# A change to a kernel

A Trainium2 kernel in raw Bass. Each change is traced through the code before it is run; then its result is given, and at the end why.

## The inputs

From the reference program:

~~~python
D_MODEL = 1024
BATCH = 1
SEQ = 128
DEPTH = 2
DEC_BATCH = 1
DEC_SEQ = 128
PAST_LEN = 128
GRID_W = 64
HEAD_DIM = 64
ROPE_THETA = 10000.0
ROPE_FREQS = HEAD_DIM // 4
Q_BLOCK = 128
RMS_EPS = 1e-6
N_EVEN = (DEPTH + 1) // 2
N_ODD = DEPTH // 2
A_Q_HEADS = 8
A_KV_HEADS = 2
A_GROUP = A_Q_HEADS // A_KV_HEADS
B_HEADS = 4
B_V_DIM = 2 * HEAD_DIM
A_Q_W = A_Q_HEADS * HEAD_DIM
A_KV_W = A_KV_HEADS * HEAD_DIM
B_QK_W = B_HEADS * 2 * HEAD_DIM
B_V_W = B_HEADS * B_V_DIM
AB_IN = A_Q_W + 2 * A_KV_W + 2 * B_QK_W + B_V_W
AB_OUT = A_Q_W + B_V_W
AB_SPLITS = (A_Q_W, A_Q_W + A_KV_W, A_Q_W + 2 * A_KV_W, A_Q_W + 2 * A_KV_W + B_QK_W,
             A_Q_W + 2 * A_KV_W + 2 * B_QK_W)
C_HEADS = 16
C_WIDTH = C_HEADS * HEAD_DIM
NA_ROWS = 8
NA_COLS = 16
N_EXPERTS = 16
N_GROUPS = 4
EXPERTS_PER_GROUP = N_EXPERTS // N_GROUPS
TOP_K = 2
D_EXPERT = 1024
kernel_name = 'hybrid_diffusion_prefix_step'
F32 = jnp.float32
~~~

The reference program's inputs, by name, type and shape:

~~~text
x_prompt: float32 [1, 128, 1024]
x_sample: float32 [1, 128, 1024]
cache_a_k: float32 [1, 1, 128, 2, 64]
cache_a_v: float32 [1, 1, 128, 2, 64]
cache_b_k: float32 [1, 1, 128, 4, 2, 64]
cache_b_v: float32 [1, 1, 128, 4, 128]
cache_c_k: float32 [1, 1, 128, 16, 64]
cache_c_v: float32 [1, 1, 128, 16, 64]
c: float32 [1, 1024]
c_ctx: float32 [1024]
w_mod: float32 [2, 1024, 6144]
b_mod: float32 [2, 6144]
norm_mix: float32 [2, 1024]
norm_ffn: float32 [2, 1024]
w_in_ab: float32 [1, 1024, 2304]
w_out_ab: float32 [1, 1024, 1024]
a_q_norm: float32 [1, 64]
a_k_norm: float32 [1, 64]
b_q_norm: float32 [1, 64]
b_k_norm: float32 [1, 64]
lam_q1: float32 [1, 64]
lam_k1: float32 [1, 64]
lam_q2: float32 [1, 64]
lam_k2: float32 [1, 64]
b_subln: float32 [1, 128]
w_in_c: float32 [1, 1024, 3072]
w_out_c: float32 [1, 1024, 1024]
c_q_norm: float32 [1, 64]
c_k_norm: float32 [1, 64]
c_rpb: float32 [1, 16, 15, 31]
w_router: float32 [1024, 16]
b_router: float32 [16]
w_gate: float32 [2, 16, 1024, 1024]
w_up: float32 [2, 16, 1024, 1024]
w_down: float32 [2, 16, 1024, 1024]
~~~

## The kernel

This version passes the check below. Parts that the changes do not touch are left out, as marked.

~~~python
import numpy as np
import concourse.bass as bass
from concourse import mybir
from contextlib import ExitStack
F32 = mybir.dt.float32
I32 = mybir.dt.int32
ALU = mybir.AluOpType
ACT = mybir.ActivationFunctionType
AX = mybir.AxisListType
D = 1024
P = 128
DC = D // P
TT = 2
LAYERS = 2
HD = 64
GRID_W = 64
# ... lines 17 to 21 left out
NE, NG, EG = 16, 4, 4
NA_COLS = 16
# ... lines 24 to 26 left out
SLOTS = 6
CAP = 64
ROUNDS_MAX = TT * P // CAP
PAIRS = NE // 2
# ... lines 31 to 33 left out
OUTSIDE = AHEAD + 2
# ... lines 35 to 38 left out
for _name, _n in (("ident", P), ("mhalf", HD),
                  ("upper", P), ("ones", P), ("iota", CAP), ("selg", 8),
                  ("neg", P), ("low4", 16), ("cos", HD), ("ssin", HD), ("thr", ROUNDS_MAX - 1),
                  ("before", ROUNDS_MAX * NE)):
# ... lines 43 to 46 left out
def constants():
# ... lines 48 to 61 left out
    first = np.clip(col - NA_COLS // 2, 0, GRID_W - NA_COLS)
    inside = (col[None, :] >= first[:, None]) & (col[None, :] < first[:, None] + NA_COLS)
# ... lines 64 to 72 left out
    block("before")[:] = -1.0 - CAP * np.repeat(np.arange(ROUNDS_MAX), NE)[None, :]
# ... lines 74 to 89 left out
FILL = {
    0: {"front": [("in", 0, 1), ("hT", 0, 0), ("in", 1, 1), ("in", 2, 1), ("in", 3, 1)],
        "head": [("mod", 0, 1, 0), ("in", 4, 1), ("mod", 0, 1, 1), ("in", 0, 0), ("mod", 0, 1, 2), ("in", 1, 0)],
        "keys": [("mod", 0, 1, 3), ("in", 2, 0)],
        "scores": [("in", 3, 0)],
        0: [("in", 4, 0), ("modT", 1), ("mod", 0, 2, 0)],
        1: [("T", 0), ("mod", 0, 2, 1), ("mod", 0, 2, 2), ("mod", 0, 2, 3)],
        2: [("modT", 2), ("mod", 1, 0, 0), ("mod", 1, 0, 1)],
        3: [("mod", 1, 0, 2), ("oT", 1), ("mod", 1, 0, 3)],
        4: [("wo", 0, 1), ("nextT", 0)],
        5: [("wo", 1, 1)],
# ... lines 101 to 107 stand in the diff
        "keys": [("in", 0, 0), ("in", 1, 0)],
        "scores": [("in", 2, 0), ("in", 3, 0)],
        0: [("in", 4, 0)],
        1: [("T", 0), ("mod", 1, 2, 0), ("in", 5, 0)],
        2: [("mod", 1, 2, 1)],
        3: [("mod", 1, 2, 2)],
        4: [("wo", 0, 1)],
# ... lines 115 to 121 stand in the diff
    if kind == "mod":
        return []
    if kind == "in":
        return [("qkv", l) + rest]
    if kind == "nextT":
        return [("modT", 1) + rest]
    if kind == "T":
        return [("T", l, rest[0], i) for i in range(2 + K_JOBS[l, rest[0]])]
    if kind == "hT":
        return [("hT", l) + rest + (h,) for h in range(2)]
    if kind == "xT":
        return [("xT", l, h) for h in range(2)]
# ... lines 134 to 140 stand in the diff
def dense_units(l):
    inputs, out = [("in", l, u) for u in range(IN_UNITS[l])], [("out", l, u) for u in range(2)]
    mods = lambda l, g: [("mod", l, g, k) for k in range(4)]
    if l == 0:
        return mods(0, 0) + inputs + mods(0, 1) + mods(0, 2) + mods(1, 0) + out + mods(1, 1)
    scales = mods(1, 2)
# ... lines 147 to 149 left out
def released(l):
    order = [("mod", 0, 0, k) for k in range(4)] if l == 0 else []
    for point in points(l):
        for item in FILL[l].get(point, []):
            if item[0] == "mod":
                order.append(item)
            elif item[0] in ("in", "wo") and item[2] == 0:
                order.append(("in" if item[0] == "in" else "out", l, item[1]))
    return order
EMPTIED_BY = {"vecT": "dve", "bT": "dve", "modT": "dve", "T": "act", "S": "act", "PT": "act",
              "O": "dve", "oT": "act", "wo": "dve", "hk": "act", "rc": "dve", "pos": "dve", "count": "dve"}
# ... lines 161 to 167 left out
def psum_jobs():
    names = [("vecT",), ("bT",)]
    for l in range(LAYERS):
        def add(*items):
            for item in items:
                names.extend(banks_of(l, item))
        add(("hT", 0, 1))
        if l == 0:
            add(("modT", 0))
# ... lines 177 to 192 left out
    def engine(name):
        kind = name[0]
        if kind == "hT":
            return "act" if name[2:4] == (1, 0) else ("act", "dve")[name[4]]
        if kind == "xT":
            return ("act", "dve")[name[2]]
        if kind == "rt":
# ... lines 200 to 205 left out
def build(nc, a):
    ctx = ExitStack()
    with ctx:
        def sb(name, shape, dt=F32):
            return ctx.enter_context(nc.sbuf_tensor(name, shape, dt))
        def sem(name):
            return ctx.enter_context(nc.semaphore(name))
        ring = [sb(f"ring{i}", [P, DC, UC]) for i in range(SLOTS)]
# ... lines 214 to 217 left out
        hT = sb("hT", [P, DC, TT * P])
# ... lines 219 to 227 left out
        cond = sb("cond", [P, DC, 32])
        modc = sb("modc", [P, LAYERS, 4, TT, DC])
# ... lines 230 to 233 left out
        wr = sb("wr", [P, DC, NE])
        br = sb("br", [P, NE])
        rc = sb("rc", [P, NE])
        lg = sb("lg", [P, NE])
# ... lines 238 to 242 left out
        sco = sb("sco", [P, TT, NE])
        sel = sb("sel", [P, TT, NE])
        cmp = sb("cmp", [P, 128])
        cmq = sb("cmq", [P, 128])
        top = sb("top", [P, TT, NE])
        gsum = sb("gsum", [P, TT * NG])
        chosen = sb("chosen", [P, TT, NE])
        gate = sb("gate", [P, TT, NE])
# ... lines 251 to 253 left out
        wr0 = cmq[:, :].rearrange("p (c e) -> p c e", c=DC)
        rounds = sb("rounds", [P, 1], I32)
        slot_of = sb("slot_of", [P, TT, NE])
        SLOT_COLS = ROUNDS_MAX * NE + 2
        slot_t = sb("slot_t", [P, TT, SLOT_COLS])
        gate_t = sb("gate_t", [P, TT, SLOT_COLS])
        bank = [ctx.enter_context(nc.psum_tensor(f"bank{i}", [P, 512], F32)) for i in range(8)]
        sums_bank = bank[0]
# ... lines 262 to 274 left out
        in_gbuf = gbuf[:, :, :].rearrange("p c n -> p (c n)").rearrange("p (c n) -> p c n", c=DC)
# ... lines 276 to 291 left out
        hT_flat = hT[:, :, :].rearrange("p c n -> p (c n)")
# ... lines 293 to 303 left out
        filled = sem("bank_filled")
        emptied = {"act": sem("bank_emptied_act"), "dve": sem("bank_emptied_dve")}
        last_mod = [sem(f"last_first_mod_loaded{r}") for r in range(2)]
        dense_ld = [sem(f"dense_loaded{i}") for i in range(SLOTS)]
        moe_used = [sem(f"moe_used{l}") for l in range(LAYERS)]
        moe_ld = [[sem(f"moe_loaded{l}_{i}") for i in range(SLOTS)] for l in range(LAYERS)]
        last_ld = [[sem(f"last_loaded{l}_{i}") for i in range(len(LAST_PIECES))] for l in range(LAYERS)]
        ahead_ld = [[sem(f"ahead_loaded{l}_{e}") for e in range(2)] for l in range(LAYERS)]
        ld_first, ld_const, ld_vec, ld_gb, ld_small, ld_router = (
            sem(n) for n in ("ld_first_const", "ld_const", "ld_vec", "ld_gate_bias", "ld_small", "ld_router"))
        ld_x = [sem(f"ld_x{t}") for t in range(TT)]
        ld_cache = [sem(f"ld_cache{l}") for l in range(LAYERS)]
        ld_bias = sem("ld_bias")
        turns = sem("turns")
        gbuf_unit_loaded = sem("gbuf_unit_loaded")
        out_kv = [sem(f"out_kv{l}") for l in range(LAYERS)]
        out_y = sem("out_y")
        cleared = sem("cleared")
        sig_ready, cond_ready, lam_dot, lam_exp, lam_ready = (
            sem(n) for n in ("sig_ready", "cond_ready", "lam_dot", "lam_exp", "lam_ready"))
        gate_spread = [sem(f"gate_spread{t}") for t in range(TT)]
        gates_out = sem("gates_out")
        gate_rows = nc.dram_tensor("gate_rows", (LAYERS, TT, D), F32, kind="Internal").ap()
        copies, bias_copied = nc.dram_tensor("bias_copies", (16, 3, 64, 32), F32, kind="Internal").ap(), sem("bias_copied")
# ... lines 328 to 333 stand in the diff
        max_ready, shared, o_ready = (sem(n) for n in ("max_ready", "probs_shared", "o_ready"))
        prompt_scored = sem("prompt_scored")
        router_scaled = sem("router_scaled")
        logit_max, mask_ready, rounds_ready = (sem(n) for n in ("logit_max", "mask_ready", "rounds_ready"))
        dve_step = sem("dve_step")
        M = [{n: sem(f"{n}{l}") for n in (
# ... lines 340 to 351 left out
            powers["norm", l, 1, 1], powers["norm", l, 1, 0] = ss[:, 1:2], ss[:, 0:1]
        jobs = [j for j in psum_jobs() if j]
        number = {name: k for k, (name, _) in enumerate(jobs)}
        engine_of = dict(jobs)
        done_at, seen = {}, {"act": 0, "dve": 0}
        for name, eng in jobs:
# ... lines 358 to 363 stand in the diff
            if j is None:
                after_loop.update(range(k, k + 7))
            else:
                k += 1
        units = ring_units(0) + ring_units(1)
        N0 = len(ring_units(0))
        mods_used = {u: i + 1 for i, u in enumerate(u for l in range(LAYERS) for u in released(l) if u[0] == "mod")}
# ... lines 371 to 373 left out
        for l in range(LAYERS):
            first = list(range(SLOTS)) if l == 0 else [MOE_RING[0][(i - OUTSIDE) % SLOTS] for i in range(SLOTS)]
            mine = ring_units(l)
            assert sorted(mine) == sorted(free_order[l])
            for i, u in enumerate(mine):
                place[u] = first[i] if i < SLOTS else place[free_order[l][i - SLOTS]]
# ... lines 380 to 394 left out
        def fill(name):
            return number[name] + 1
# ... lines 397 to 400 left out
        def read_at(unit):
            if unit[0] == "mod":
                l, group, k = unit[1:]
                return mod_used, mods_used[unit]
            kind, l, u = unit
            return filled, fill({"in": ("qkv", l, u, 0), "out": ("wo", l, u, 0)}[kind])
        def emptied_by(name):
            return emptied[engine_of[name]], done_at[name]
        def last_bank(t, u):
            return bank[2 + 2 * t + u]
        def bank_of(name):
            return bank[1 + (number[name] + SHIFT) % 7]
# ... lines 413 to 428 left out
        def _(sp):
            def load(g):
                u, slot = units[g], dense_slot(g)
                if u[0] == "mod":
                    l, group, k = u[1:]
                    src = a["w_mod"][l].rearrange("(p r) n -> p r n", r=8)[:, 2 * k:2 * k + 2, GC * group:GC * (group + 1)]
# ... lines 435 to 437 left out
            def experts(l):
# ... lines 439 to 486 left out
                sp.wait_ge(filled, fill(("S", l) + turn(l, TURNS - 1) + (1,)))
                load_ahead(0)
                load_kept(0, 3)
                sp.wait_ge(filled, fill(("wo", l, 1, 1)))
                load_ahead(1)
                sp.wait_ge(*emptied_by(("wo", l, 1, 1)))
                load_kept(1, 0)
                if l == 0:
                    sp.wait_ge(filled, fill(("oT", 0, 0)))
                load_kept(1, 3, 0)
                sp.wait_ge(filled, fill(last_value))
# ... lines 498 to 500 left out
                for k in range(free, SLOTS):
                    load_first(k)
                    if k == free + 1:
                        sp.wait_ge(filled, fill(("wo", l, 1, 0)))
                        load_kept(0, 1)
                        sp.wait_ge(*emptied_by(("wo", l, 1, 0)))
                        load_kept(1, 1)
                sp.wait_ge(filled, fill(("hT", l, 1, 0, 1)))
                load_kept(1, 2)
                sp.wait_ge(gates_taken, 3 + l)
                sp.wait_ge(filled, fill(("modT", 1, 1 + l)))
# ... lines 512 to 565 left out
        def _(pool):
# ... lines 567 to 576 left out
            pool.wait_ge(filled, fill(("qkv", 0, 1, 1)))
# ... lines 578 to 600 left out
            def spread_gates(l):
# ... lines 602 to 604 left out
                if l == 1:
                    pool.wait_ge(x_ready, 8)
                    pool.wait_ge(filled, fill(("S", 1) + turn(1, BATCHES - 1) + (1,)))
# ... lines 608 to 611 left out
            for l in range(LAYERS):
                if l == 1:
                    power("norm", 1, 0, 1)
                    power("norm", 1, 0, 0)
                    pool.wait_ge(filled, fill(("qkv", 1, 1, 1)))
# ... lines 617 to 626 left out
                pool.wait_ge(*emptied_by(("qkv", l, IN_UNITS[l] - 1, 0)))
# ... lines 628 to 643 left out
        def _(pe):
            order = iter(range(len(jobs)))
            def bank_free(name):
                k = number[name]
                assert k == next(order), name
                if k >= 7 and k not in after_loop:
                    pe.wait_ge(*emptied_by(jobs[k - 7][0]))
                return bank_of(name)
# ... lines 652 to 656 left out
            def transposes(name, parts):
                b = bank_free(name)
                for i, src in enumerate(parts):
                    ins = pe.transpose(b[:, i * P:(i + 1) * P], src, K("ident"))
                ins.then_inc(filled, 1)
            def mod(l, group, k):
                halves = (l, group, k) == (0, 0, 3)
# ... lines 664 to 669 stand in the diff
                            norm(0, 0, 1)
                            keep_busy(3, bank[5])
                        pe.wait_ge(last_mod[r], 16)
                    for j in range(4):
                        rows, cols = slice(32 * j, 32 * j + 32), w[:, r, :]
                        if 2 * group + j // 2 in (2, 5):
                            out, cols = sums_bank[rows, :], cols[:, UC * j:UC * (j + 1)]
                        else:
                            out = sums_bank[rows, :].rearrange("m (p c) -> m p c", c=4)
# ... lines 679 to 682 left out
            def mod_transposed(l, group):
                pe.wait_ge(mod_emptied, 3 * l + group + 1)
                if (l, group) == (0, 0):
                    keep_busy(1)
                b = bank_free(("modT", l, group))
# ... lines 688 to 690 left out
            def norm(l, kind, t):
                pe.wait_ge(xn_ready, 4 * l + 2 * kind + 2 - t)
                for h in range(2):
                    transposes(("hT", l, kind, t, h), [channels(xn(kind, t), 4 * h + i) for i in range(4)])
                if (l, kind, t) == (1, 1, 0):
                    keep_busy(5)
            def keep_busy(times, where=sums_bank):
                for _ in range(times):
                    pe.matmul(where[:, 0:P], K("ident"), K("ident"), start=True, stop=True)
            def project(l, u, t):
                if ("in", l, u) == APART:
                    pe.wait_ge(gbuf_unit_loaded, 16)
                    w = in_gbuf
                else:
# ... lines 705 to 714 stand in the diff
                b = bank_free(("wo", l, u, t))
                pe.wait_ge(*emptied_by(("O", l, t, ORDER[l][-1])))
                if l == 0:
                    pe.wait_ge(*emptied_by(("oT", 0, t)))
                for c in range(DC):
                    ins = pe.matmul(b[:, :], oT(l, t, c), w[:, c, :], start=c == 0, stop=c == DC - 1)
# ... lines 721 to 741 left out
            def scores(l, j):
                t, b = turn(l, j)
                if j % BATCHES == 0:
                    for i in range(2 + K_JOBS[l, t]):
                        pe.wait_ge(*emptied_by(("T", l, t, i)))
                nk = P * (1 + t)
                banks = [bank_free(("S", l, t, b, e)) for e in range(2)]
# ... lines 749 to 765 left out
            def values(l, j):
                t, b = turn(l, j)
                X, pt = qkv[t], PTs[:, j % 2]
                ob = bank_free(("O", l, t, b))
                for k in range(pt_jobs(l, t, b)):
                    pe.wait_ge(*emptied_by(("PT", l, t, b, k)))
                if j % BATCHES == 0:
                    pe.wait_ge(*emptied_by(("qkv", l, IN_UNITS[l] - 1, t)))
# ... lines 774 to 781 left out
                elif l == 0:
# ... lines 783 to 796 left out
            def logits(l, t):
                if t == 0:
                    pe.wait_ge(router_scaled, l + 1)
                pe.wait_ge(ld_router, 32)
                b = bank_free(("rt", l, t))
                for c in range(DC):
                    if c % 4 == 0:
# ... lines 804 to 822 stand in the diff
                    transposes(("xT", l, h), [channels(x[:, 0, :], 4 * h + i) for i in range(4)])
                if l == 1:
                    pe.wait_ge(mod_emptied, 6)
                    keep_busy(2)
            def positions(l):
                pe.wait_ge(ld_const, 16)
                if l == 1:
                    keep_busy(2)
                pe.wait_ge(mask_ready, l + 1)
                b = bank_free(("pos", l))
# ... lines 833 to 835 left out
                b = bank_free(("count", l))
                pe.matmul(b[:, 0:16], K("ones"), chosen[:, 0, :], start=True, stop=False)
                pe.matmul(b[:, 0:16], K("ones"), chosen[:, 1, :], start=False, stop=True).then_inc(filled, 1)
            def meanwhile(l, point):
                job = {"in": project, "modT": mod_transposed, "wo": out_project, "rt": logits, "hk": token_rows,
                       "oT": outputs_transposed, "hT": norm, "T": heads_transposed, "pos": positions}
                for item in FILL[l].get(point, []):
                    if item[0] == "mod":
                        mod(*item[1:])
                    elif item[0] == "nextT":
                        mod_transposed(1, item[1])
                    elif item[0] in ("rc", "xT"):
                        {"rc": shift_logits, "xT": rows_transposed}[item[0]](l)
# ... lines 849 to 864 left out
            def experts(l):
                m = M[l]
                def gather(n, halves=(0, 1)):
                    first = isinstance(n, int) and n == 0
                    pe.wait_ge(m["picked"], n + 1)
                    for h in halves:
                        if not first:
                            pe.wait_ge(m["gate_taken"], 2 * n + h - 1)
                        for c in range(4):
                            for t in range(TT):
                                at = (4 * h + c) * P
                                ins = pe.matmul(bank[2 if first and h else h][:, c * P:(c + 1) * P], htok(t)[:, at:at + P], pick[:, t, :],
# ... lines 877 to 884 left out
                def product(n, k, banks, lhs, ready, half_done=None):
# ... lines 886 to 891 left out
                    for e in range(2):
                        if apart:
                            pe.wait_ge(m[f"kept_loaded{e}"], 128)
                        elif kept:
# ... lines 896 to 938 left out
                        pe.matmul(bank[4 + 2 * t + u][:, :], K("selg")[:, i:i + 1].to_broadcast([P, P]), gates[:, l, :],
                                  start=True, stop=True).then_inc(m["gates_spread"], 1)
                def last_scatter():
                    for t in (1, 0):
                        for h in range(2):
                            pe.wait_ge(m["yd_gated"], 3 - 2 * t + h)
# ... lines 945 to 951 stand in the diff
                        ins = pe.transpose(bank[4 + h][:, c * P:(c + 1) * P], quarter(hid, h, c), K("ident"))
                    ins.then_inc(m["ht_done"], 1)
                last = number["modT", 1, 1] if l == 0 else number["count", 1]
                before, behind = ([jobs[k][0] for k in range(last - 6, last + 1) if (bank_of(jobs[k][0]) is bank[1]) == first] for first in (True, False))
                pe.wait_ge(*emptied_by(before[0]))
                for t in range(TT):
                    for h in range(2):
                        pe.wait_ge(*emptied_by(("hk", l, t, h)))
                pe.sem_inc(moe_used[l], SLOTS + OUTSIDE)
                def pair(n, final=False):
                    product(n, 0, (0, 1), hgT, m["hg_ready"])
                    if isinstance(n, int) and n == 0:
                        for name in behind:
                            pe.wait_ge(*emptied_by(name))
# ... lines 966 to 999 left out
                keep_busy(3 if l else 2)
# ... lines 1001 to 1011 left out
            for name, rows in ((("vecT",), vecs), (("bT",), bvec)):
                n, b = rows.shape[0], bank_free(name)
                for c in range(DC):
                    ins = pe.transpose(b[:, c * n:(c + 1) * n], channels(rows, c), K("ident")[0:n, 0:n])
                ins.then_inc(filled, 1)
            pe.wait_ge(cond_ready, 1)
            for k in range(4):
                mod(0, 0, k)
# ... lines 1020 to 1026 stand in the diff
                attention(l)
                experts(l)
        @block.scalar
        def _(act):
            for row, src in ((0, a["c_ctx"]), (1, a["c"]), (2, a["norm_mix"]), (4, a["norm_ffn"])):
                n = 2 if row >= 2 else 1
# ... lines 1033 to 1036 left out
            def mod(l, group):
                g = 3 * l + group
                act.wait_ge(mod_used, 4 * g + 4)
                if g:
                    act.wait_ge(filled, fill(("modT",) + divmod(g - 1, 3)))
                    act.wait_ge(gates_taken, 2 * l + max(group - 1, 0))
                act.activation(m4[:, :], sums_bank[:, :], ACT.Copy).then_inc(mod_emptied, 1)
# ... lines 1044 to 1050 left out
                                       accum_out=ss[:, at:at + 1]).then_inc(half_squares if u == 0 else ssq_ready, 1)
                    return
                act.wait_ge(*((ld_x[t], 16) if done == 0 else (x_ready, done - 2 * t)))
                act.activation(xn(kind, t), x[:, t, :], ACT.Square, accum_out=ss[:, t:t + 1]).then_inc(ssq_ready, 1)
            def modulate(l, kind, t):
                act.wait_ge(mod_ready, 2 * l + kind + 1)
# ... lines 1057 to 1062 stand in the diff
                        act.wait_ge(filled, fill(name))
                    ins = act.activation(hT[:, c, t * P:(t + 1) * P], bank_of(name)[:, c % 4 * P:(c % 4 + 1) * P], ACT.Identity,
                                         bias=modc[:, l, 2 * kind, t, c:c + 1], scale=modc[:, l, 2 * kind + 1, t, c:c + 1])
                ins.then_inc(emptied["act"], 1)
            def rows_transposed(l):
                name = ("xT", l, 0)
                act.wait_ge(filled, fill(name))
                act.activation(hT[:, 0:4, 0:P], bank_of(name)[:, :].rearrange("p (c q) -> p c q", c=4), ACT.Copy).then_inc(emptied["act"], 1)
            def router(l, t):
                act.wait_ge(logit_max, TT * l + 2 - t)
                ins = act.activation(sco[:, t, :], bank_of(("rt", l, 1))[:, 0:NE] if t else lg[:, :], ACT.Exp, bias=st2[:, t:t + 1],
                                     accum_out=st2[:, 2 + t:3 + t])
                ins.then_inc(emptied["act"] if t else prompt_scored, 1)
            def token_rows(l, t):
                act.wait_ge(out_kv[l], 64 if l == 0 else 32)
                for h in range(2):
                    name = ("hk", l, t, h)
                    act.wait_ge(filled, fill(name))
                    act.activation(htok(t)[:, h * UC:(h + 1) * UC], bank_of(name)[:, :], ACT.Copy).then_inc(emptied["act"], 1)
            def project(l, u, t):
                name, n, m = ("qkv", l, u, t), unit_cols(("in", l, u)), squared_cols(l, u)
                b = bank_of(name)
                act.wait_ge(filled, fill(name))
# ... lines 1086 to 1090 left out
                else:
                    ins.then_inc(emptied["act"], 1)
            def heads_transposed(l, t):
                own = P * t
                for i in range(2 + K_JOBS[l, t]):
                    name = ("T", l, t, i)
                    act.wait_ge(filled, fill(name))
                    src = bank_of(name)[:, :].rearrange("p (c q) -> p c q", c=4)
                    if i < 2:
                        dst = QT[:, 4 * i:4 * i + 4, :]
                    elif l == 1:
                        at = 0 if i >= 4 else own
                        dst = KT[:, 4 * (i % 2):4 * (i % 2) + 4, at:at + P]
                    elif i == 2:
                        for kv in range(2):
                            for half in range(2):
                                ins = act.activation(KT[64 * half:64 * half + 64, kv, 0:own + P],
                                                     bank_of(name)[64 * kv:64 * kv + 64, 0:own + P], ACT.Copy)
                        ins.then_inc(emptied["act"], 1)
# ... lines 1110 to 1113 left out
                    act.activation(dst, src, ACT.Copy).then_inc(emptied["act"], 1)
            def exps(l, j):
# ... lines 1116 to 1118 left out
                if j >= 2:
                    pt, pb = turn(l, j - 2)
                    act.wait_ge(filled, fill(("PT", l, pt, pb, pt_jobs(l, pt, pb) - 1)))
                for e in range(2):
                    for i in range(2):
                        h = 2 * e + i
                        ins = act.activation(PR[:, j % 2, h, 0:nk], bank_of(("S", l, t, b, e))[:, i * nk:(i + 1) * nk], ACT.Exp,
                                             bias=nm[:, j % 2, h:h + 1], scale=SCALE, accum_out=rs[:, j % 2, h:h + 1])
                    ins.then_inc(emptied["act"], 1)
            def probs_transposed(l, j):
# ... lines 1129 to 1131 left out
                for k in range(pt_jobs(l, t, b)):
                    name = ("PT", l, t, b, k)
                    act.wait_ge(filled, fill(name))
                    act.activation(PTs[:, j % 2, k * per:(k + 1) * per, :],
                                   bank_of(name)[:, 0:per * P].rearrange("p (c q) -> p c q", c=per),
                                   ACT.Copy).then_inc(emptied["act"], 1)
            def outputs_transposed(l, t):
                act.wait_ge(filled, fill(("oT", 0, t)))
                act.activation(oT(0, t, 4, 4), bank_of(("oT", 0, t))[:, :], ACT.Copy).then_inc(emptied["act"], 1)
            def meanwhile(l, point):
                for item in FILL[l].get(point, []):
                    if item[0] == "in" and engine_of[("qkv", l) + item[1:]] == "act" or item[0] == "in" and squared_cols(l, item[1]):
                        project(l, *item[1:])
                    elif item[0] == "mod" and item[3] == 3:
                        mod(*item[1:3])
                    elif item[0] in ("oT", "hT", "T"):
                        {"oT": outputs_transposed, "hT": modulate, "T": heads_transposed}[item[0]](l, *item[1:])
# ... lines 1149 to 1164 left out
            def experts(l):
                m = M[l]
                def gathered(n):
                    for h in range(2):
                        act.wait_ge(m["gathered"], 2 * n + h + 1)
                        first = isinstance(n, int) and n == 0
                        act.activation(hgT[:, 4 * h:4 * h + 4, :], bank[2 if first and h else h][:, :].rearrange("p (c s) -> p c s", c=4),
# ... lines 1172 to 1207 left out
            act.wait_ge(*emptied_by(("vecT",)))
            act.activation(sig[:, :], vT[:, 0:16], ACT.Sigmoid).then_inc(sig_ready, 1)
            for l in range(LAYERS):
                norm(l, 0, 1)
                if l == 0:
                    mod(0, 0)
                modulate(l, 0, 1)
                norm(l, 0, 0)
                meanwhile(l, "front")
                if l == 0:
                    act.wait_ge(lam_dot, 1)
# ... lines 1219 to 1228 stand in the diff
                    mod(1, 1)
                token_rows(l, 0)
                experts(l)
        @block.vector
        def _(dve):
            steps = [0]
# ... lines 1235 to 1243 left out
            def mod(l, group):
                name = ("modT", l, group)
                dve.wait_ge(filled, fill(name))
                columns = bank_of(name)[:, :].rearrange("p (c j s) -> p s j c", c=4, j=4)[:, 0:TT, :, :]
                shaped = [v for v in (2 * group, 2 * group + 1) if v not in (2, 5)]
# ... lines 1249 to 1253 left out
                ins.then_inc(emptied["dve"], 1)
                for v in (2, 5):
                    if v // 2 == group:
# ... lines 1257 to 1265 left out
                if group != 1:
                    dve.wait_ge(*emptied_by(name))
                    dst, g0 = modc[:, l, 1 if group == 0 else 3, :, :], 16 + 8 * group + 8 * l
                    dve.scalar_tensor_tensor(out=dst, in0=dst, scalar=1.0, in1=vT[:, g0:g0 + 8].unsqueeze(1).to_broadcast([P, TT, DC]),
                                             op0=ALU.add, op1=ALU.mult).then_inc(mod_ready, 1)
                if group == 2:
                    dve.wait_ge(mod_ready, 2 * l + 2)
                    dve.wait_ge(ld_router, 32)
                    dve.tensor_tensor(wr0, wr[:, :, :], modc[:, l, 3, 0, :].unsqueeze(2).to_broadcast([P, DC, NE]), ALU.mult).then_inc(router_scaled, 1)
# ... lines 1275 to 1283 left out
                ask(("norm", l, kind, t), D)
            def normed_rows(l, kind, t):
                taken(("norm", l, kind, t))
                dve.tensor_scalar(xn(kind, t), x[:, t, :], ss[:, t:t + 1], None, ALU.mult).then_inc(xn_ready, 1)
            def modulate(l, kind, t):
                dve.wait_ge(mod_ready, 2 * l + kind + 1)
# ... lines 1290 to 1303 stand in the diff
            def largest_logit(l, t):
# ... lines 1305 to 1311 stand in the diff
                then(dve.tensor_reduce(st2[:, t:t + 1], bank_of(name)[:, 0:NE] if t else lg[:, :], AX.X, ALU.max))
                dve.tensor_scalar(st2[:, t:t + 1], st2[:, t:t + 1], -1.0, None, ALU.mult).then_inc(logit_max, 1)
            def project(l, u, t):
                name, n, m = ("qkv", l, u, t), unit_cols(("in", l, u)), squared_cols(l, u)
                if m:
                    dve.wait_ge(squares, squares_of(name))
                    at = 32 * t + u * (UC // HD)
                    dve.tensor_reduce(hss[:, at:at + m // HD], bank_of(name)[:, 0:m].rearrange("p (h d) -> p h d", d=HD),
                                      AX.X, ALU.add).then_inc(emptied["dve"], 1)
                elif t == 1:
                    dve.wait_ge(filled, fill(name))
                    dve.tensor_copy(qkv[1][:, u * UC:u * UC + n], bank_of(name)[:, 0:n]).then_inc(emptied["dve"], 1)
            def heads_of(t, lo, n):
                return qkv[t][:, lo:lo + n * HD].rearrange("p (h d) -> p h d", d=HD)
            def qk_asked(l, t):
                dve.wait_ge(*emptied_by(("qkv", l, 3, t)))
# ... lines 1328 to 1364 left out
            def maxima(l, j):
                t, b = turn(l, j)
                nk = P * (1 + t)
                if j >= 2:
                    dve.wait_ge(*emptied_by(("S", l) + turn(l, j - 2) + (1,)))
                if (l, t) == (1, 1):
                    if j == 0:
                        dve.wait_ge(bias_masked, 1)
                    for e in range(2):
                        name = ("S", l, t, b, e)
                        dve.wait_ge(filled, fill(name))
                        s = bank_of(name)[:, 0:2 * nk].rearrange("p (h k) -> p h k", h=2)[:, :, P:2 * P]
                        ins = dve.tensor_tensor(s, s, bias[:, 4 * b + e:4 * b + e + 3:2, :], ALU.add)
                    then(ins)
                for e in range(2):
                    name = ("S", l, t, b, e)
                    dve.wait_ge(filled, fill(name))
                    s = bank_of(name)[:, 0:2 * nk].rearrange("p (h k) -> p h k", h=2)
# ... lines 1383 to 1385 left out
            def shares(l, j):
                t, b = turn(l, j)
                nk, s, r = P * (1 + t), j % 2, rinv[:, j % 2, :]
                dve.wait_ge(*emptied_by(("S", l, t, b, 1)))
# ... lines 1390 to 1402 left out
            def outputs(l, j):
                t, b = turn(l, j)
                name = ("O", l, t, b)
                dve.wait_ge(filled, fill(name))
                at = 768 + 256 * (b - 2)
                dst = qkv[t][:, at:at + 256] if l == 0 and b >= 2 else oT(l, t, 2 * b, 2)
                dve.tensor_copy(dst, bank_of(name)[:, 0:256]).then_inc(emptied["dve"], 1)
            def sub_asked(t):
                v = qkv[t][:, 768:1280].rearrange("p (h d) -> p h d", h=4)
                w = qkv[t][:, 0:512].rearrange("p (h d) -> p h d", h=4)
                dve.wait_ge(*emptied_by(("O", 0, t, 3)))
# ... lines 1414 to 1421 left out
            def out_project(l, u, t):
                name, k, cols = ("wo", l, u, t), 2 * t + u, slice(u * UC, (u + 1) * UC)
                dve.wait_ge(gate_spread[t], 16 * (l + 1))
                dve.wait_ge(filled, fill(name))
                dve.tensor_tensor(tmp[:, k % 2, :], bank_of(name)[:, :], gbuf[:, k, :], ALU.mult).then_inc(emptied["dve"], 1)
                dve.wait_ge(*emptied_by(name))
                dve.tensor_tensor(x[:, t, cols], x[:, t, cols], tmp[:, k % 2, :], ALU.add).then_inc(x_ready, 1)
            def meanwhile(l, point):
                for item in FILL[l].get(point, []):
                    if item[0] in ("in", "modT", "wo", "hT"):
                        {"in": project, "modT": mod, "wo": out_project, "hT": modulate}[item[0]](l, *item[1:])
                    elif item[0] == "nextT":
                        mod(1, item[1])
# ... lines 1435 to 1475 left out
            def router(l):
                flat = lambda v: v[:, :, :].rearrange("p t e -> p (t e)")
                per_token = lambda v: v.unsqueeze(2).to_broadcast([P, TT, NE])
                dve.wait_ge(*emptied_by(("rt", l, 1)))
                dve.wait_ge(prompt_scored, l + 1)
                then(dve.reciprocal(st2[:, 2:4], st2[:, 2:4]))
                then(dve.tensor_tensor(sco[:, :, :], sco[:, :, :], per_token(st2[:, 2:4]), ALU.mult))
                then(dve.tensor_tensor(sel[:, :, :], sco[:, :, :], br[:, :].unsqueeze(1).to_broadcast([P, TT, NE]), ALU.add))
                dve.wait_ge(ld_const, 16)
                beaten(flat(top), flat(sel), TT * NG, EG)
                then(dve.scalar_tensor_tensor(out=flat(chosen), in0=flat(top), scalar=float(EG - 2), in1=flat(sel), op0=ALU.is_lt, op1=ALU.mult))
                dve.tensor_scalar(flat(top), flat(top), float(EG - 2), None, ALU.is_lt)
                then(dve.tensor_reduce(gsum[:, :], flat(chosen).rearrange("p (g i) -> p g i", i=EG), AX.X, ALU.add))
                beaten(cnt8[:, :], gsum[:, :], TT, NG)
                by_group = lambda v: flat(v).rearrange("p (g i) -> p g i", i=EG)
                dve.scalar_tensor_tensor(out=by_group(chosen), in0=cnt8[:, :].unsqueeze(2).to_broadcast([P, TT * NG, EG]), scalar=0.0,
                                         in1=by_group(top), op0=ALU.is_equal, op1=ALU.mult).then_inc(mask_ready, 1)
                dve.wait_ge(mask_ready, l + 1)
                then(dve.tensor_tensor(gate[:, :, :], sco[:, :, :], chosen[:, :, :], ALU.mult))
                then(dve.tensor_reduce(st2[:, 2:4], gate[:, :, :], AX.X, ALU.add))
                then(dve.reciprocal(st2[:, 2:4], st2[:, 2:4]))
                then(dve.tensor_tensor(gate[:, :, :], gate[:, :, :], per_token(st2[:, 2:4]), ALU.mult))
                by_rounds = lambda v: v.unsqueeze(1).to_broadcast([P, ROUNDS_MAX, NE])
                table = lambda v, t: v[:, t, 0:ROUNDS_MAX * NE].rearrange("p (r e) -> p r e", e=NE)
                dve.memset(slot_t[:, :, ROUNDS_MAX * NE:], -1.0)
                dve.memset(gate_t[:, :, ROUNDS_MAX * NE:], 0.0)
                for t in range(TT):
                    dve.tensor_copy(table(gate_t, t), by_rounds(gate[:, t, :]))
                name = ("pos", l)
                dve.wait_ge(filled, fill(name))
                b = bank_of(name)
                dve.scalar_tensor_tensor(out=slot_of[:, :, :], in0=b[:, 0:32].rearrange("p (t e) -> p t e", t=TT), scalar=1.0,
                                         in1=chosen[:, :, :], op0=ALU.add, op1=ALU.mult).then_inc(emptied["dve"], 1)
                dve.wait_ge(*emptied_by(name))
            def slots(l):
                name = ("count", l)
                by_rounds = lambda v: v.unsqueeze(1).to_broadcast([P, ROUNDS_MAX, NE])
                table = lambda v, t: v[:, t, 0:ROUNDS_MAX * NE].rearrange("p (r e) -> p r e", e=NE)
                dve.wait_ge(filled, fill(name))
                dve.tensor_reduce(cnt[:, 0:1], bank_of(name)[:, 0:16], AX.X, ALU.max).then_inc(emptied["dve"], 1)
                dve.wait_ge(*emptied_by(name))
                for t in range(TT):
                    ins = dve.tensor_tensor(table(slot_t, t), by_rounds(slot_of[:, t, :]), K("before").rearrange("p (r e) -> p r e", e=NE), ALU.add)
# ... lines 1519 to 1524 left out
            def experts(l):
# ... lines 1526 to 1548 left out
                def hidden(n, h):
# ... lines 1550 to 1553 left out
                    elif isinstance(n, int) and n == 0:
# ... lines 1555 to 1605 left out
                if l == 0:
                    mod(1, 1)
# ... lines 1608 to 1614 left out
                if l == 0:
                    add_last(end, 1, 0)
                    add_last(end, 1, 1)
                    gate_down(0, 0)
                    norm_asked(1, 0, 1)
                    gate_down(0, 1)
                    normed_rows(1, 0, 1)
# ... lines 1622 to 1627 stand in the diff
                    gate_down(0, 0)
                    gate_down(0, 1)
                    for t in (1, 0):
                        for u in range(2):
                            add_last(end, t, u)
            for name, dst in ((("vecT",), vT), (("bT",), bT)):
                dve.wait_ge(filled, fill(name))
                dve.tensor_copy(dst[:, :].rearrange("p (r c) -> p c r", c=DC),
                                bank_of(name)[:, 0:dst.shape[1]].rearrange("p (c r) -> p c r", c=DC)).then_inc(emptied["dve"], 1)
# ... lines 1637 to 1640 left out
            for l in range(LAYERS):
                if l == 0:
                    norm_asked(0, 0, 1)
                    normed_rows(0, 0, 1)
                    mod(0, 0)
# ... lines 1646 to 1655 left out
                qk_norm(l, 1)
                if l == 0:
                    rotate()
                    dve.wait_ge(lam_exp, 1)
                    then(dve.tensor_tensor(lam[:, 0:1], lam[:, 3:4], lam[:, 2:3], ALU.subtract))
                    then(dve.tensor_scalar(lam[:, 0:1], lam[:, 0:1], -LAM_INIT, None, ALU.add))
# ... lines 1662 to 1670 stand in the diff
                router(l)
                experts(l)
_INS = ["x_prompt", "x_sample", "cache_a_k", "cache_a_v", "cache_b_k", "cache_b_v", "cache_c_k", "cache_c_v",
        "c", "c_ctx", "w_mod", "b_mod", "norm_mix", "norm_ffn", "w_in_ab", "w_out_ab", "a_q_norm", "a_k_norm",
        "b_q_norm", "b_k_norm", "lam_q1", "lam_k1", "lam_q2", "lam_k2", "b_subln", "w_in_c", "w_out_c",
        "c_q_norm", "c_k_norm", "c_rpb", "w_router", "b_router", "w_gate", "w_up", "w_down"]
# ... lines 1677 to 1697 left out
~~~

## The check

Each version is built for the chip and then run in the instruction-level simulator with its race detector on. The run must end, and the outputs must be finite and agree with the reference within bounds. A version can fail by a data race, a semaphore race, a deadlock, NaN or inf, wrong values, a read of memory that it has not written, or a refusal by the build. The simulator fills memory that was never written with NaN and refuses most reads of bytes that still belong to an earlier tile. The race detector takes semaphore waits and drains, with what follows from them, as order. Queue order serves between TensorE's matmuls and transposes, except in the row-tile case below; on another engine it does not order a compute instruction's write after an earlier compute instruction's read, whatever the distance. It also counts as data races, when nothing orders them, two engines on one PSUM bank and 32-partition quadrant, reads included; two matmuls from different row tiles of one tiling mode into one bank and quadrant; and two Pool instructions in which different Q7 cores both read or both write the same 16 partitions, the cores being counted from each operand's start partition. A wait on an engine's compute instruction covers its earlier compute instructions. Most reads of SBUF or PSUM bytes last written under another tensor's name are refused, padding included.

## Change 1, to the kernel above

~~~diff
--- before.py
+++ after.py
@@ -101,7 +101,7 @@
         (6,): [("mod", 1, 1, 0)],
         6: [("oT", 0)],
         (7,): [("mod", 1, 1, 1)],
-        7: [("hT", 1, 1), ("wo", 0, 0), ("rt", 1), ("wo", 1, 0), ("rc",), ("xT",), ("mod", 1, 1, 2),
+        7: [("hT", 1, 1), ("wo", 0, 0), ("rt", 1), ("hk", 1), ("wo", 1, 0), ("rc",), ("xT",), ("mod", 1, 1, 2),
             ("rt", 0), ("hT", 1, 0), ("mod", 1, 1, 3), ("hk", 0), ("pos",), ("nextT", 1)]},
     1: {"front": [("in", 0, 1), ("hT", 0, 0), ("in", 1, 1), ("in", 2, 1), ("in", 3, 1)],
         "head": [("in", 4, 1), ("in", 5, 1)],
@@ -115,7 +115,7 @@
         5: [("wo", 1, 1)],
         (6,): [("mod", 1, 2, 3)],
         (7,): [("modT", 2)],
-        7: [("hT", 1, 1), ("wo", 0, 0), ("rt", 1), ("wo", 1, 0), ("rc",), ("xT",),
+        7: [("hT", 1, 1), ("wo", 0, 0), ("hk", 1), ("wo", 1, 0), ("rt", 1), ("xT",),
             ("rt", 0), ("hT", 1, 0), ("hk", 0), ("pos",)]}}
 def banks_of(l, item):
     kind, rest = item[0], item[1:]
@@ -134,7 +134,7 @@
     if kind == "hk":
         return [("hk", l, rest[0], h) for h in range(2)]
     if kind == "rt":
-        return [("rt", l, rest[0])] + (banks_of(l, ("hk", 1)) if rest[0] else [])
+        return [("rt", l, rest[0])]
     if kind == "pos":
         return [("pos", l), ("count", l)]
     return [(kind, l) + rest]
@@ -328,6 +328,8 @@
         mod_used, mod_emptied, mod_ready, gates_taken = (
             sem(n) for n in ("mod_used", "mod_emptied", "mod_ready", "gates_taken"))
         half_squares = sem("half_squares")
+        shift_ready, shift_taken = sem("shift_logits_ready"), sem("shift_logits_taken")
+        chunk_ready = {"act": sem("chunk_modulated_act"), "dve": sem("chunk_modulated_dve")}
         power_asked, power_taken = sem("power_asked"), sem("power_taken")
         ssq_ready, xn_ready, x_ready = sem("ssq_ready"), sem("xn_ready"), sem("x_ready")
         copied, squares, normed, bias_masked = sem("qkv_copied"), sem("squares"), sem("qk_normed"), sem("bias_masked")
@@ -358,6 +360,8 @@
             seen[eng] += 1
             done_at[name] = seen[eng]
         one, other = ("modT", 0, 0), ("hT", 0, 0, 1, 1)
+        done_at[one], done_at[other] = done_at[other], done_at[one]
+        one, other = ("rt", 1, 1), ("xT", 1, 0)
         done_at[one], done_at[other] = done_at[other], done_at[one]
         after_loop, k = set(), 0
         for j in psum_jobs():
@@ -664,6 +668,8 @@
                 w = rows2[3 if halves else arrived(("mod", l, group, k))]
                 if k == 0 and 3 * l + group:
                     pe.wait_ge(mod_emptied, 3 * l + group)
+                if (l, group, k) == (1, 2, 0):
+                    pe.wait_ge(shift_taken, 1)
                 for r in range(2):
                     if halves:
                         if r == 1:
@@ -705,10 +711,17 @@
                     w = ring[arrived(("in", l, u))]
                 n = unit_cols(("in", l, u))
                 b = bank_free(("qkv", l, u, t))
+                first = (u, t) == (0, 1)
                 for h in range(2):
-                    pe.wait_ge(*emptied_by(("hT", l, 0, t, h)))
-                for c in range(DC):
-                    ins = pe.matmul(b[:, 0:n], hT[:, c, t * P:(t + 1) * P], w[:, c, 0:n], start=c == 0, stop=c == DC - 1)
+                    if not first:
+                        pe.wait_ge(*emptied_by(("hT", l, 0, t, h)))
+                for i in range(DC):
+                    c = 4 * ((i + 1) % 2) + i // 2
+                    if first and i < 6:
+                        pe.wait_ge(chunk_ready[("dve", "act")[i % 2]], 3 * l + i // 2 + 1)
+                    elif first:
+                        pe.wait_ge(*emptied_by(("hT", l, 0, t, (i + 1) % 2)))
+                    ins = pe.matmul(b[:, 0:n], hT[:, c, t * P:(t + 1) * P], w[:, c, 0:n], start=i == 0, stop=i == DC - 1)
                 ins.then_inc(filled, 1)
             def out_project(l, u, t):
                 w = ring[arrived(("out", l, u))]
@@ -804,19 +817,17 @@
                         pe.wait_ge(*emptied_by(("hT", l, 1, 1, c // 4) if t else ("xT", l, c // 4)))
                     ins = pe.matmul(b[:, 0:NE], hT[:, c, t * P:(t + 1) * P], (wr if t else wr0)[:, c, :], start=c == 0, stop=c == DC - 1)
                 ins.then_inc(filled, 1)
-                if t == 1:
-                    token_rows(l, 1)
             def token_rows(l, t):
                 for h in range(2):
                     pe.wait_ge(*emptied_by(("hT", l, 1, t, h)))
                     transposes(("hk", l, t, h), [hT[:, 4 * h + i, t * P:(t + 1) * P] for i in range(4)])
             def shift_logits(l):
-                pe.wait_ge(mod_ready, 2 * l + 2)
+                pe.wait_ge(*emptied_by(("modT", l, 1)))
                 pe.wait_ge(ld_router, 32)
-                b = bank_free(("rc", l))
+                b = bank_free(("rc", 0)) if l == 0 else sums_bank
                 for c in range(DC):
                     ins = pe.matmul(b[:, 0:NE], modc[:, l, 2, 0, c:c + 1].to_broadcast([P, P]), wr[:, c, :], start=c == 0, stop=c == DC - 1)
-                ins.then_inc(filled, 1)
+                ins.then_inc(filled if l == 0 else shift_ready, 1)
             def rows_transposed(l):
                 pe.wait_ge(x_ready, 8 * l + 4)
                 for h in range(2):
@@ -945,7 +956,7 @@
                             pe.matmul(last_bank(t, h)[:, :], GT[:, t, :], ydg[t][:, h * UC:(h + 1) * UC],
                                       start=True, stop=True).then_inc(m["scattered"], 1)
                         if (l, t) == (0, 1):
-                            keep_busy(8)
+                            shift_logits(1)
                 def hidden_transposed(n, h):
                     pe.wait_ge(m["hid_done"], 2 * n + h + 1)
                     for c in range(4):
@@ -1020,7 +1031,6 @@
             for l in range(LAYERS):
                 if l == 1:
                     norm(1, 0, 1)
-                    keep_busy(7)
                 else:
                     mod_transposed(0, 0)
                 meanwhile(l, "front")
@@ -1057,6 +1067,8 @@
                 name = ("hT", l, kind, t, 0)
                 act.wait_ge(filled, fill(name))
                 for c in range(8 if (kind, t) == (1, 0) else 4):
+                    if (kind, t) == (0, 1) and c:
+                        ins.then_inc(chunk_ready["act"], 1)
                     if c == 4:
                         ins.then_inc(emptied["act"], 1)
                         name = ("hT", l, 1, 0, 1)
@@ -1219,10 +1231,13 @@
                     act.activation(lam[:, 2:4], lam[:, 0:2], ACT.Exp).then_inc(lam_exp, 1)
                 attention(l)
                 modulate(l, 1, 1)
-                router(l, 1)
+                if l == 0:
+                    router(l, 1)
                 token_rows(l, 1)
                 norm(l, 1, 0)
                 rows_transposed(l)
+                if l == 1:
+                    router(l, 1)
                 router(l, 0)
                 modulate(l, 1, 0)
                 if l == 0:
@@ -1290,14 +1305,17 @@
                 name = ("hT", l, kind, t, 1)
                 dve.wait_ge(filled, fill(name))
                 for c in range(4):
+                    if (kind, t) == (0, 1) and c:
+                        ins.then_inc(chunk_ready["dve"], 1)
                     ins = dve.tensor_scalar(hT[:, 4 + c, t * P:(t + 1) * P], bank_of(name)[:, c * P:(c + 1) * P],
                                             modc[:, l, 2 * kind + 1, t, 4 + c:5 + c], modc[:, l, 2 * kind, t, 4 + c:5 + c],
                                             ALU.mult, ALU.add)
                 ins.then_inc(emptied["dve"], 1)
             def prompt_rows(l):
-                name = ("rc", l)
-                dve.wait_ge(filled, fill(name))
-                dve.tensor_copy(rc[:, :], bank_of(name)[:, 0:NE]).then_inc(emptied["dve"], 1)
+                if l == 0:
+                    name = ("rc", 0)
+                    dve.wait_ge(filled, fill(name))
+                    dve.tensor_copy(rc[:, :], bank_of(name)[:, 0:NE]).then_inc(emptied["dve"], 1)
                 name = ("xT", l, 1)
                 dve.wait_ge(filled, fill(name))
                 dve.tensor_copy(hT[:, 4:8, 0:P], bank_of(name)[:, :].rearrange("p (c q) -> p c q", c=4)).then_inc(emptied["dve"], 1)
@@ -1305,7 +1323,7 @@
                 name = ("rt", l, t)
                 dve.wait_ge(filled, fill(name))
                 if t == 0:
-                    dve.wait_ge(*emptied_by(("rc", l)))
+                    dve.wait_ge(*(emptied_by(("rc", 0)) if l == 0 else (shift_taken, 1)))
                     dve.scalar_tensor_tensor(out=lg[:, :], in0=bank_of(name)[:, 0:NE], scalar=ss[:, 0:1], in1=rc[:, :],
                                              op0=ALU.mult, op1=ALU.add).then_inc(emptied["dve"], 1)
                     dve.wait_ge(*emptied_by(name))
@@ -1622,6 +1640,8 @@
                     add_last(end, 0, 0)
                     modulate(1, 0, 1)
                     add_last(end, 0, 1)
+                    dve.wait_ge(shift_ready, 1)
+                    dve.tensor_copy(rc[:, :], sums_bank[:, 0:NE]).then_inc(shift_taken, 1)
                     norm_asked(1, 0, 0)
                     normed_rows(1, 0, 0)
                 else:
@@ -1662,9 +1682,12 @@
                 attention(l)
                 modulate(l, 1, 1)
                 out_project(l, 0, 0)
-                largest_logit(l, 1)
+                if l == 0:
+                    largest_logit(l, 1)
                 out_project(l, 1, 0)
                 prompt_rows(l)
+                if l == 1:
+                    largest_logit(l, 1)
                 norm_asked(l, 1, 0)
                 normed_rows(l, 1, 0)
                 largest_logit(l, 0)
~~~

### Trace

1. The diff, in order.
- FILL[0] point 7: `("hk", 1)` becomes its own item after `("rt", 1)`.
- FILL[1] point 7: `hk 1` moves before `wo 1 0`, `rt 1` after it, and `("rc",)` goes.
- `banks_of("rt")` no longer adds the `hk` names.
- New semaphores `shift_ready`, `shift_taken`, `chunk_ready` (act, dve).
- `done_at` swap for `("rt",1,1)` and `("xT",1,0)`.
- PE `mod` waits on `shift_taken` at (1,2,0).
- `project`: new chunk order and chunk waits when `(u, t) == (0, 1)`.
- `logits` loses its `token_rows` call.
- `shift_logits`: wait is now the emptied count of modT; layer 1 writes `sums_bank` (bank 0).
- `last_scatter`: `keep_busy(8)` becomes `shift_logits(1)`; `keep_busy(7)` after `norm(1, 0, 1)` goes.
- ACT and DVE `modulate` raise `chunk_ready`. ACT and DVE move the layer-1 router work for t=1. DVE copies `rc` inside `experts(0)`, and `largest_logit` waits on `shift_taken`.

2. Job order at layer 0. Old names: rt1, hk1h0, hk1h1 from one item. New: the same three from two items. PE `meanwhile` maps `"hk": token_rows`. Numbers and banks of layer 0 do not move.

3. Job order at layer 1, numbered from 0 within point 7: hT h0=0, hT h1=1, wo00=2, hk h0=3, hk h1=4, wo10=5, rt1=6, xT0=7, xT1=8, rt0=9, hT10 h0=10, h1=11, hk0 h0=12, h1=13, pos=14, count=15. PE issues in this order, so `assert k == next(order)` holds, and `shift_logits(1)` takes no job.
ACT empties hT h0, hk, hk, xT0, rt1, while names run hk, hk, rt1, xT0. Does the count mislead? The swap gives xT0 the smaller value and rt1 the larger, which is ACT's order (`rows_transposed(l)` then `router(l, 1)`). DVE empties hT h1, wo00, wo10, xT1, rt0, matching the names without rc.

4. Can layer 1 lock up? PE rt0 needs xT0, xT1 and wo00 emptied. ACT reaches xT0 after hk and `norm(1,1,0)`, which needs x from wo10, already issued on PE. DVE `largest_logit(1,1)` follows `prompt_rows` and needs rt1, issued before xT. `logit_max` reaches 3, and ACT waits `TT * l + 2 - t` = 3; the next is 4. hk0 h1 needs rt1 emptied, which ACT does before `modulate(1,1,0)`. No cycle appears.

5. ACT's `token_rows(1,1)` no longer stands behind a wait on `logit_max`. hk h0 is filled only after PE's wo00, and hk h1 also after DVE emptied hT h1, so DVE's `out_project(1,0,0)`, the logit work and, for hk h0, DVE's `modulate(1,1,1)` became unordered with it. Those touch tmp, gbuf, x, st2, hT and modc. The line that places `htok` is left out; nothing printed shows an overlap.

6. Banks at `experts(1)` rotate by one, as one job is gone. `before` and `behind` are computed from `bank_of`, so they follow. The last seven jobs are rt0, hT10 h0/h1, hk0 h0/h1, pos, count, the same set as before. `gather(0)` also writes bank 2 early. It waits on `picked`, which DVE raises after it has emptied rt0 and pos; count is covered by the waits on the `before` and `behind` names. The `picked` lines are left out, but the seven names are unchanged.

7. Chunk waits in `project(l,0,1)`. i=0: c=4*1+0=4, waits dve 3l+1. i=1: c=0, act 3l+1. i=2: c=5, dve 3l+2. i=5: c=2, act 3l+3. i=6: c=7, waits `hT` h=1 emptied. i=7: c=3, waits h=0. All eight chunks occur once, with w indexed by the same c; `start=i == 0` and `stop=i == DC - 1`.
Increments: in `modulate` with (kind,t)=(0,1) each engine raises after chunks 0, 1, 2, and chunk 3 raises `emptied`. Three per layer, so layer 1 waits 4, 5, 6. One producer each, in order.

8. The first matmul now starts while hT's banks are still read. Its own bank is another of the seven, two jobs or more from hT's. At layer 1 it is an `after_loop` job with no `bank_free` wait. Formerly it waited on both engines' whole halves; is an earlier reader of its bank now exposed? On DVE, the first chunk instruction follows `add_last(end, 0, 0)`, exactly what the old wait covered before `add_last(end, 0, 1)`. On ACT, `xn_ready` is raised after the norm was answered, which follows ACT's `ssq_ready`, raised after ACT's `experts(0)`. Both are still covered.

9. modc[:, 1, 2, 0] is vector 3, formed in group 1 (`shaped` keeps only v=3), by DVE `mod(1, 1)` early in its experts(0) work. The wait `emptied_by(("modT", l, 1))` is on `ins`; lines 1249 to 1253 are left out, but group 0 waits on the same count before rereading modc, so `ins` is the modc write. The modT(1,1) job was issued on PE at point 7, and DVE's part does not depend on the scatter. `wr` is waited with 32 in both layers, so one load serves both. Operands are SBUF, output PSUM: legal.

10. Bank 0 hazards. Before the write: `keep_busy(8)` wrote bank 0 on all 128 partitions at this very point, so the new write meets the same readers, with extra waits.
After it: who overwrites columns 0 to 15 before DVE copies? PE goes on with scatters into `last_bank` 2 and 3, then `norm(1,0,1)`; `keep_busy(7)` there is gone. `project(1,0,1)` uses the ring of banks 1 to 7. Next `norm(1,0,0)` waits for `xn_ready`, which DVE raises in `normed_rows(1, 0, 0)` after the `rc` copy, so everything later on PE follows the copy. `mod(1,2,0)` also waits `shift_taken`.
The `keep_busy(3 if l else 2)` at line 1000 would matter if it came after the scatter; the call order is left out. It also runs at layer 1, where no PE work follows the scatter, which speaks for a place before it.

11. `rc` write after read: the last reader is layer 0's `scalar_tensor_tensor`, followed by `dve.wait_ge(*emptied_by(name))` on its own count. That wait orders the overwrite. The layer-1 reader waits `(shift_taken, 1)`. Layer 0's own rc path is intact.

12. DVE waits on `shift_ready` after `add_last(end, 0, 1)`. PE raises it before the t=0 scatters, so it cannot be behind DVE's need. `modulate(1,0,1)` before it needs PE's `norm(1,0,1)`, which precedes any PE wait on `shift_taken`.

13. Moved `rt1` after `wo10`: SP loads on `wo(l,1,0)` filled could reuse something rt1 reads. rt1 reads hT and `wr`. hT is read again by later jobs; at layer 1 the old `rc` matmuls read `wr` after wo10 too. No printed line frees either.

14. Weighing. No certain fault was met. The riskiest new access is PE's write of bank 0 in `last_scatter` with DVE's copy to `rc`, closed by `shift_ready`, by `normed_rows(1, 0, 0)` standing after the copy, and by the wait on `shift_taken` in `mod`. The remaining doubts are unseen lines: line 1000's place, `htok`'s place and the number of semaphores. The forecast is a pass.

Verdict before the run: it passes the check (chance of passing: 83 in 100).

### Result

The version passed the check. It also gave the right result on a Trainium2 chip.

## Why change 1 passed

A near version failed with a data race:

~~~text
PsumBankConflict: PSUM bank conflict (core 0): PE WRITE(bank2) and the earlier DVE READ(bank2) both use PSUM bank 2, partitions 0-31, and nothing orders them: the earlier instruction is DVE instruction #360 and engine PE is only synchronized with DVE instructions through #359.
Prior Instruction I-5140 : DVE TensorTensor wait:S[scattered0]>=R[DVE_tmp_5137] out=[dt.float32@x_set:[[2048, 128], [1, 512]]] in=[dt.float32@x_set:[[2048, 128], [1, 512]], dt.float32@bank2_set:[[512, 128], [1, 512]]] op=AluOpType.add  update:S[x_ready]++1
[cut]
~~~

From that version to this one:

~~~diff
--- before.py
+++ after.py
@@ -717,9 +717,9 @@
                         pe.wait_ge(*emptied_by(("hT", l, 0, t, h)))
                 for i in range(DC):
-                    c = 4 * (i % 2) + i // 2
+                    c = 4 * ((i + 1) % 2) + i // 2
                     if first and i < 6:
-                        pe.wait_ge(chunk_ready[("act", "dve")[i % 2]], 3 * l + i // 2 + 1)
+                        pe.wait_ge(chunk_ready[("dve", "act")[i % 2]], 3 * l + i // 2 + 1)
                     elif first:
-                        pe.wait_ge(*emptied_by(("hT", l, 0, t, i % 2)))
+                        pe.wait_ge(*emptied_by(("hT", l, 0, t, (i + 1) % 2)))
                     ins = pe.matmul(b[:, 0:n], hT[:, c, t * P:(t + 1) * P], w[:, c, 0:n], start=i == 0, stop=i == DC - 1)
                 ins.then_inc(filled, 1)
~~~

The riskiest place is the first matmul of `project(1, 0, 1)`. At layer 1 its PSUM job follows the loop, so the printed `after_loop` test appears to skip the `bank_free` wait. The chunk wait must therefore cover the bank's earlier readers.

DVE runs `normed_rows(1, 0, 1)`, then `add_last(end, 0, 0)`, then `modulate(1, 0, 1)`. The last scatter for that addition used `bank[2 + 2 * t + u]`, which is bank 2 for t=0, u=0. PE's `norm` waits on `xn_ready`, which is raised before the addition. Of the waits ahead of the projection's first matmul, only one on DVE's first modulated chunk covers it, and `c = 4 * ((i + 1) % 2) + i // 2` with `("dve", "act")[i % 2]` puts that wait before i=0.

The near version waited for ACT first. Its i=0 matmul could write bank 2 while DVE instruction #360, a `TensorTensor` that reads bank2 and raises `x_ready`, was unordered. PE was "only synchronized with DVE instructions through #359", which is likely `normed_rows`. The DVE wait at i=1 came too late.

The rule comes from the check and the message, and the PSUM skill page agrees: two engines on one bank and quadrant need order. ACT's earlier reads are covered through `ssq_ready` and `xn_ready`.

The trace in hindsight. The forecast was right. Step 8 decided it, with step 7's "i=0: c=4*1+0=4, waits dve 3l+1": the first DVE chunk follows `add_last(end, 0, 0)`, so the bank's reader is covered. It did not say that starting with ACT would break this.

Step 8 is false in "two jobs or more from hT's". PE issues `norm(1, 0, 1)` and then `project(1, 0, 1)`, and `bank_free` asserts consecutive jobs, so the projection is one job after hT's h=1. At layer 0, modT between them makes it two. The banks still differ, so its finding stands.

Step 13's support "hT is read again by later jobs" holds only for the t=0 half. At layer 1 `hk 1` now comes before `rt1`, and no later printed job reads the t=1 half of `hT` that `rt1` reads. That no load reuses that half rests on left-out lines and on the pass.

Steps 5, 9 and 10 rested partly on left-out lines: `htok`'s place, `ins` in `mod`, and the late `keep_busy`. The pass shows no fault there in this run.

To carry over. When a matmul group's wait on whole operands is split into per-chunk waits, check that the waits before its first write still cover the earlier readers of its PSUM bank, including which engine's chunk comes first.
